# A change to a kernel

A Trainium2 kernel in raw Bass. Each change is traced through the code before it is run; then its result is given, and at the end why.

## The inputs

From the reference program:

~~~python
D_MODEL = 1024
BATCH = 1
SEQ = 512
DEPTH = 2
DEC_BATCH = 1
DEC_SEQ = 32
PAST_LEN = 256
CHUNK = 64
QBLK = 128
RBLK = 16
N_AB = (DEPTH + 1) // 2
N_CD = DEPTH // 2
A_HEADS = 4
A_DK = 128
A_DV = 128
B_HEADS = 4
B_DK = 64
B_DV = 128
B_GATE_RANK = 16
B_GATE_NORM = 16.0
C_HEADS = 8
C_HD = 64
D_HEADS = 8
D_KV_HEADS = 2
D_HD = 64
IDX_HEADS = 4
IDX_DIM = 64
IDX_TOPK_MAX = 256
IDX_SCALE = (IDX_DIM ** -0.5) * (IDX_HEADS ** -0.5)
FFN_HIDDEN = ((8 * D_MODEL // 3 + 255) // 256) * 256
AB_SIZES = (A_HEADS * A_DK, A_HEADS * A_DK, A_HEADS * A_DV, A_HEADS * A_DV,
            B_HEADS * B_DK, B_HEADS * B_DK, B_HEADS * B_DV, B_HEADS * B_DV, B_GATE_RANK)
AB_IN = sum(AB_SIZES)
AB_MIX = A_HEADS * A_DV + B_HEADS * B_DV
CD_SIZES = (C_HEADS * C_HD, C_HEADS * C_HD, C_HEADS * C_HD, C_HEADS,
            D_HEADS * D_HD, D_KV_HEADS * D_HD, D_KV_HEADS * D_HD, IDX_HEADS * IDX_DIM, IDX_DIM, IDX_HEADS)
CD_IN = sum(CD_SIZES)
F32 = jnp.float32
def setup_inputs(seed: int = 0) -> dict:
    key = jax.random.key(seed)
    ks = iter(jax.random.split(key, 32))
    def nrm(shape, scale=1.0, offset=0.0):
        return offset + scale * jax.random.normal(next(ks), shape, dtype=F32)
    return {
        'x_prompt': nrm((BATCH, SEQ, D_MODEL)),
        'x_sample': nrm((DEC_BATCH, DEC_SEQ, D_MODEL)),
        'state_hgrn': nrm((N_AB, DEC_BATCH, A_HEADS, A_DK, A_DV), 0.5),
        'state_gla': nrm((N_AB, DEC_BATCH, B_HEADS, B_DK, B_DV), 1.0),
        'cache_fox_k': nrm((N_CD, DEC_BATCH, PAST_LEN, C_HEADS, C_HD)),
        'cache_fox_v': nrm((N_CD, DEC_BATCH, PAST_LEN, C_HEADS, C_HD)),
        'cache_fox_logf': jax.nn.log_sigmoid(nrm((N_CD, DEC_BATCH, PAST_LEN, C_HEADS), 0.5, 2.0)),
        'cache_dsa_k': nrm((N_CD, DEC_BATCH, PAST_LEN, D_KV_HEADS, D_HD)),
        'cache_dsa_v': nrm((N_CD, DEC_BATCH, PAST_LEN, D_KV_HEADS, D_HD)),
        'cache_dsa_ik': nrm((N_CD, DEC_BATCH, PAST_LEN, IDX_DIM)),
        'norm_mix': nrm((DEPTH, D_MODEL), 0.05, 1.0),
        'norm_ffn': nrm((DEPTH, D_MODEL), 0.05, 1.0),
        'norm_final': nrm((D_MODEL,), 0.05, 1.0),
        'ab_w_in': nrm((N_AB, D_MODEL, AB_IN), D_MODEL ** -0.5),
        'ab_w_out': nrm((N_AB, AB_MIX, D_MODEL), AB_MIX ** -0.5),
        'hgrn_lb_logits': nrm((N_AB + 1, A_HEADS * A_DK), 0.5),
        'hgrn_gnorm': nrm((N_AB, A_DV), 0.05, 1.0),
        'gla_w_gk': nrm((N_AB, B_GATE_RANK, B_HEADS * B_DK), B_GATE_RANK ** -0.5),
        'gla_b_gk': nrm((N_AB, B_HEADS * B_DK), 0.1),
        'gla_gnorm': nrm((N_AB, B_DV), 0.05, 1.0),
        'cd_w_in': nrm((N_CD, D_MODEL, CD_IN), D_MODEL ** -0.5),
        'cd_w_out': nrm((N_CD, CD_MIX, D_MODEL), CD_MIX ** -0.5),
        'fox_f_bias': nrm((N_CD, C_HEADS), 0.1, 2.0),
        'ffn_w_in': nrm((DEPTH, D_MODEL, 2 * FFN_HIDDEN), D_MODEL ** -0.5),
        'ffn_w_out': nrm((DEPTH, FFN_HIDDEN, D_MODEL), FFN_HIDDEN ** -0.5),
    }
def setup_inputs(seed=0):
    import zlib
    import numpy as np
    out = dict(_drawn_inputs(seed))
    spreads = {}
    factors = {}
    for name, (base, spread) in spreads.items():
        noise = np.random.default_rng([zlib.crc32(name.encode()), seed]).standard_normal(out[name].shape)
        drawn = base * np.exp(spread * noise) if base else spread * noise
        out[name] = __import__('jax').numpy.asarray(drawn.astype(out[name].dtype))
    for name, factor in factors.items():
        out[name] = (out[name] * factor).astype(out[name].dtype)
    return out
~~~

## The kernel

This version passes the check below. Parts that the changes do not touch are left out, as marked.

~~~python
from contextlib import ExitStack
import concourse.bass as bass
from concourse import mybir
ALU = mybir.AluOpType
ACT = mybir.ActivationFunctionType
F32 = mybir.dt.float32
F32R = mybir.dt.float32r
BF16 = mybir.dt.bfloat16
U32 = mybir.dt.uint32
AX_X = mybir.AxisListType.X
P = 128
SLOTS = 4
# ... lines 13 to 23 left out
def build(nc, I, O):
    D = I["x_prompt"].shape[2]
    TP = I["x_prompt"].shape[1]
    TS = I["x_sample"].shape[1]
    T = TP + TS
    KT = D // P
    NT = TP // P
    HALF = T // 2
    AH, ADK, ADV = I["state_hgrn"].shape[2:]
# ... lines 33 to 40 left out
    BLK = 32
    MID = BLK // 2 - 1
    NB = TP // BLK
# ... lines 44 to 52 left out
    assert T == (NB + 1) * BLK and TS == BLK and D == 1024 and ADK == ADV == BDV == P and BDK == 64
# ... lines 54 to 80 left out
    NU = len(units)
# ... lines 82 to 85 left out
    c_key, c_query, c_gates = [], [], [[] for _ in units]
# ... lines 87 to 90 left out
    def plan_key(u):
        if u < NU:
# ... lines 93 to 96 left out
    def plan_query(u):
        if u < NU:
            kind, i = units[u]
            unit_chunk(c_query, (AQ if kind == "a" else BQ) + i * P)
# ... lines 101 to 158 left out
    use = [0] * SLOTS
# ... lines 160 to 168 left out
    with ExitStack() as ctx:
# ... lines 170 to 185 left out
        small = sb("small", [P, 128])
        AR = 17408
        arena = sb("arena", [P, AR])
        ps = ctx.enter_context(nc.psum_tensor("ps", [P, 8, 512], F32))
# ... lines 190 to 217 left out
        eps_c = small[:, 0:1]
# ... lines 219 to 227 left out
        rcol = small[:, 44:44 + NT + 1]
# ... lines 229 to 255 left out
        rst = area((NB + 1) * ADV).rearrange("p (n v) -> p n v", n=NB + 1)
# ... lines 257 to 263 left out
        cm = small[:, 1:25]
        lb, oml = small[:, 25:29], small[:, 29:33]
        tail_, ee = small[:, 33:33 + NB + 1], small[:, 50:50 + NB + 1]
        ex = [small[:, 67 + 17 * r:84 + 17 * r] for r in range(2)]
        tx = sb("tx", [P, 2, NB + 1])
# ... lines 269 to 271 left out
        r_kt, r_ktm, r_att, r_attm, r_w, r_r, r_intra, r_o, r_ors, r_tm, r_ot, m0_out = (sem(n) for n in (
            "keys_turned", "keys_copied", "att_done", "att_masked", "update_done", "state_done", "intra_done", "o_done",
            "o_rstd", "o_normed", "o_turned", "m0_out"))
        rss = [small[:, 101 + 5 * e:106 + 5 * e] for e in range(2)]
        def unit(u):
            kind, i = units[u]
            if kind == "a":
                return kind, i, [(0, P, i * ADV, i)], s0h[:, i, :]
            return kind, i, [(e * BDK, BDK, (AH + 2 * i + e) * ADV, AH + 2 * i + e) for e in range(2)], s0g[:, i, :]
        heads_before, UD, UA = ([sum(n[kind] for kind, _ in units[:u]) for u in range(NU + 1)]
# ... lines 282 to 330 left out
        nmx, psums, rec = (small[:, 9 + 8 * n:17 + 8 * n].rearrange("p (r j) -> p r j", j=2) for n in range(3))
        fb = small[:, 49:49 + CH]
# ... lines 333 to 345 left out
        NX = len(groups)
# ... lines 347 to 405 left out
        def _(pool):
# ... lines 407 to 416 left out
            ch.add(pool.memset(small[:, :], 0.0))
            ch.link(pool.memset(ones[:, :], 1.0))
            for t in (ident, identb):
                pool.affine_select(out=t[:, :], in_=t[:, :], compare_op=ALU.not_equal, fill=1.0, base=0,
                                   pattern=[[-1, P]], channel_multiplier=1).then_inc(s_const, 1)
            pool.memset(eps_c, EPS).then_inc(s_const, 1)
# ... lines 423 to 435 left out
            ch.link(pool.affine_select(out=matt[:, :], in_=matt[:, :], compare_op=ALU.is_ge, fill=0.0, base=0,
                                       pattern=[[1, P]], channel_multiplier=-1))
            mv = matt[:, :].rearrange("p (b l) -> p b l", l=BLK)
            pool.affine_select(out=mv, in_=mv, compare_op=ALU.is_ge, fill=0.0, base=0,
# ... lines 440 to 446 left out
            pool.affine_select(out=caus, in_=caus, compare_op=ALU.is_ge, fill=NEG, base=0, pattern=[[-1, P]], channel_multiplier=1)\
                .then_inc(s_m1c, 1)
            pool.memset(mb[0][0:CHUNK, CHUNK:P], NEG).then_inc(s_m1c, 1)
            for b in range(3):
                ins = pool.affine_select(out=sel[0:96], in_=sel[0:96], compare_op=ALU.not_equal, fill=1.0, base=-32 * b,
# ... lines 452 to 469 left out
        def _(act):
# ... lines 471 to 489 left out
            def rms(n, b=6):
                act.wait_ge(s_ss, n + 1)
                act.wait_ge(s_const, 3)
                if n < 4:
                    ch.link(act.activation(two(rstd), ps[:, b:b + 2, 0:HALF], ACT.Ln, bias=eps_c, scale=1.0 / D))
                    act.activation(rstd, rstd, ACT.Exp, scale=-0.5).then_inc(s_rs, 1)
                if n in (2, 4):
                    for m, i0, i1 in token_tiles:
                        ins = act.activation(rcol[0:m, i0:i1], ps[0:m, b, HALF + i0:HALF + i1], ACT.Ln if n == 2 else ACT.Sqrt,
                                             bias=eps_c[0:m], scale=1.0 / D)
# ... lines 500 to 514 left out
            def ffn_part(l, cb, itp, hx, n, last=False):
                with act.Fori(0, n // 2) as i:
                    it = itp + i
                    for k in range(4):
                        hi(cb + k + LEAD, it)
                        if k % 2 == 0:
                            wait_freed(act, cb + k, it)
                            act.activation(fsig[:, k // 2, :], fg[:, k // 2, :], ACT.Sigmoid).then_inc(f_sig, 1)
# ... lines 523 to 530 left out
                else:
                    with act.Fori(0, 2) as i:
                        for k in range(4):
                            hi(cb + 2 * n + k + LEAD, itp + i)
            def ffn(l):
                with act.Fori(0, 2) as part:
                    ffn_part(l, C_F[l], part * 6, part * PART, PART)
                ffn_part(l, C_F[l] + 48, 0, 0, FT - 2 * PART, last=True)
            for c in range(LEAD):
                hi(c)
            first_norm()
            hp = [LEAD]
            def ahead(c):
                while hp[0] <= c + LEAD:
                    hi(hp[0])
                    hp[0] += 1
            def key_gates(u):
                kind, i, hs, s0 = unit(u)
                c0, d0 = c_key[u], UD[u]
                ahead(c0)
                act.wait_ge(u_dve, d0)
                if kind == "a":
                    wait_done(act, c0)
                    act.activation(two(t1), pair(c0), ACT.Sigmoid).then_inc(frees(c0), 1)
                    act.wait_ge(u_dve, d0 + 2)
                    act.activation(t2, t2, ACT.Ln).then_inc(u_act, 1)
                else:
                    act.wait_ge(gk_done, i + 1)
                    ch.link(act.activation(two(t1), pair(("gk", u)), ACT.Abs, bias=pc("bgk", i)))
                    ch.link(act.activation(t1, t1, ACT.Exp, scale=-1.0))
                    act.activation(t1, t1, ACT.Ln, bias=ones[:, 0:1]).then_inc(u_act, 1)
            def decays(u):
                kind, a0, d0 = units[u][0], UA[u], UD[u]
                scale = 1.0 if kind == "a" else 1.0 / 16.0
                act.wait_ge(u_dve, d0 + PRE[kind] + 5)
                act.activation(ex[u % 2], ee, ACT.Exp, scale=scale).then_inc(u_act, 1)
                act.activation(tx[:, u % 2, :], tail_, ACT.Exp, scale=scale).then_inc(u_act, 1)
                act.activation(t3, t2, ACT.Exp, scale=scale).then_inc(u_act, 1)
                act.wait_ge(u_act, a0 + (5 if kind == "a" else 4))
                act.activation(t2, t2, ACT.Exp, scale=-scale).then_inc(u_act, 1)
            def query_gate(u):
                ahead(c_query[u])
                if units[u][0] == "a":
                    wait_done(act, c_query[u])
                    act.activation(two(t4), pair(c_query[u]), ACT.Sigmoid).then_inc(u_act, 1)
# ... lines 576 to 581 stand in the diff
            def turned_keys(u):
                act.wait_ge(r_kt, u + 1)
                if u > 0:
                    act.wait_ge(r_w, NW * u)
                for b in range(2):
                    act.activation(ktm[:, 2 * b:2 * b + 2, :], ps[:, 4 + b, 0:2 * P].rearrange("p (i k) -> p i k", k=P), ACT.Copy)\
                       .then_inc(r_ktm, 1)
                act.activation(ktm[0:TS, NT, :], ps[0:TS, 5, 2 * P:3 * P], ACT.Copy).then_inc(r_ktm, 1)
            def states(u):
                kind, i, hs, s0 = unit(u)
                act.wait_ge(state_final, 2 * (u + 1))
                for ko, kz, vc, hd in hs:
                    for out, n in (("p_", NB - 1), ("s_", NB)):
                        dst = O[out + "hgrn"][0, 0, hd] if kind == "a" else O[out + "gla"][0, 0, hd - AH]
                        act.dma_start(dst, rst[ko:ko + kz, n, :]).then_inc(m0_out, 16)
            def head_out(u, e):
                h = heads_before[u] + e
                act.wait_ge(r_o, h + 1)
                if h > 0:
                    act.wait_ge(r_ors, h)
                ob = obank(e)
                for t in range(NT):
                    ins = act.activation(osq[:, t * P:(t + 1) * P], ps[:, ob, t * P:(t + 1) * P], ACT.Square, accum_out=rss[e][:, t:t + 1])
                ch.link(ins)
                ch.link(act.activation(osq[0:TS, 0:P], ps[0:TS, ob + 1, 0:P], ACT.Square, accum_out=rss[e][0:TS, NT:NT + 1]))
                for m, i0, i1 in token_tiles:
                    r = rss[e][0:m, i0:i1]
                    ins = act.activation(r, r, ACT.Sqrt, bias=eps_c[0:m], scale=1.0 / ADV)
                ins.then_inc(r_ors, 1)
            def head_hi(u, e):
                h = heads_before[u] + e
                wait_freed(act, ("turn", u, e))
                act.activation(oh[:, unit(u)[2][e][3], :], osb, ACT.Copy).then_inc(o_hi, 1)
            def take_values(c0, v0):
                for c in range(c0, c0 + 4):
                    ahead(c)
                wait_done(act, c0 + 3)
                for i in range(NT):
                    act.activation(val[:, i, v0:v0 + 512], ps[:, 4 + i, :], ACT.Copy).then_inc(s_val, 1)
                act.activation(val[0:TS, NT, v0:v0 + 512], ps[0:TS, 2 * (jof[c0] % 2), :], ACT.Copy).then_inc(frees(c0), 1)
            act.wait_ge(s_lb, 2)
            act.activation(cm[:, 4:12], cm[:, 4:12], ACT.Exp).then_inc(s_lb, 1)
            take_values(0, 0)
            ahead(C_LR)
            wait_done(act, C_LR)
# ... lines 627 to 632 left out
            for u in range(NU):
# ... lines 634 to 636 left out
                if u + 1 < NU:
# ... lines 638 to 640 left out
                for step in (head_out, out_gate) if u + 1 < NU else (out_gate, head_out):
                    step(u, 0)
                states(u)
                if last(u):
                    head_out(u, 1)
                    head_hi(u, 0)
                    out_gate(u, 1)
            head_hi(NU - 1, last(NU - 1))
# ... lines 649 to 674 left out
            def take_keys(dst, n, base):
                for i in range(NT + 1):
                    m = P if i < NT else TS
                    act.wait_ge(k_turned, base + i + 1)
                    act.activation(dst[0:m, i, 0:n], ps[0:m, 4 + i % 4, 0:n], ACT.Copy).then_inc(k_taken, 1)
                act.wait_ge(k_taken, base + NT + 1)
            def attention(dsa):
                X0, PX = NX * dsa, 5 * dsa
                def exps(x):
                    act.wait_ge(at_mx, X0 + x + 1)
                    if x >= 4:
                        act.wait_ge(at_t, X0 + x - 3)
# ... lines 687 to 690 left out
                def copy_turned(s):
                    x = 2 * s
                    act.wait_ge(at_t, X0 + x + 1)
                    if s >= 1:
                        act.wait_ge(at_v, X0 + x - 1)
# ... lines 696 to 703 left out
                def outputs(x):
                    pi = pairs_end.index(x)
                    act.wait_ge(at_v, X0 + x + 1)
                    b = ps[:, 6 + (PX + pi) % 2, :]
                    if pi < 4:
                        act.activation(oh[:, 4 * dsa + pi, 0:TP], b, ACT.Copy).then_inc(at_h, 1)
                    else:
                        act.activation(oh[:, 4 * dsa:4 * dsa + 4, TP:T], b[:, 0:4 * TS].rearrange("p (t n) -> p t n", t=4), ACT.Copy)\
                           .then_inc(at_h, 1)
                for x in range(4):
                    exps(x)
                for s in range(NS + 1):
                    if s < NS:
                        copy_turned(s)
                    if 2 * s - 1 in pairs_end:
                        outputs(2 * s - 1)
# ... lines 720 to 793 left out
        def _(pe):
# ... lines 795 to 798 left out
            def job(c, xs, it=0, n=KT, M=P, ready=None, ks=None, begin=True, end=True):
                if begin:
                    pe.wait_ge(lo_done, c + 1 + 4 * it)
                    wait_pair(jof[c], 2 * it)
                s, b = c % SLOTS, 2 * (jof[c] % 2)
                ks = ks or list(range(n))
                for k in ks:
                    if ready is not None:
                        ready(k)
                    for a, (w, x) in enumerate(PASSES):
                        for h in range(2):
                            mm = pe.matmul(ps[0:M, b + h, 0:HALF], w[:, s, k * M:(k + 1) * M],
                                           xs[x][:, k, h * HALF:(h + 1) * HALF],
                                           start=(begin and k == ks[0] and a == 0), stop=(end and k == ks[-1] and a == 2))
                if end:
                    mm.then_inc(chunk_done, 1)
# ... lines 815 to 852 left out
            def ffn_part(l, cb, itp, hx, n, first=False, last=False):
                xr = xready(1 + 2 * l)
                if first:
                    job(cb, (xh, xl), itp, ready=xr)
                    norm(1 + 2 * l)
                    for k in range(1, 4):
                        job(cb + k, (xh, xl), itp, ready=xr)
                with pe.Fori(int(first), n // 2) as i:
                    for k in range(4):
                        job(cb + k, (xh, xl), itp + i, ready=xr)
                if last and l == 0:
                    turn_caches()
                with pe.Fori(0, 2) as i:
                    for k in range(4):
                        job(cb + 2 * n + k, (oh, ol), itp + i, n=n, ready=lambda k: pe.wait_ge(f_lo, FT * l + hx + k + 1))
# ... lines 868 to 871 left out
            def out_projection(c0, ready, m0=0):
                for m in range(m0, KT):
                    job(c0 + m, (oh, ol), ready=ready)
# ... lines 875 to 892 left out
            def key_jobs(u):
                kind, i, hs, s0 = unit(u)
# ... lines 895 to 899 left out
                        mm = pe.matmul(ps[:, 2 * (j % 2) + h, 0:HALF], wgk[:, i * P:(i + 1) * P],
                                       lrT[:, h * HALF:(h + 1) * HALF], start=True, stop=True)
                    mm.then_inc(gk_done, 1)
                job(c_key[u], (xh, xl))
            def at(b, n0, n1):
                k = int(n0 >= 2 * P)
                return ps[:, b + k, n0 - 2 * P * k:n1 - 2 * P * k]
            def scores(u, e, b):
                ko, kz, vc, hd = unit(u)[2][e]
                for t in range(NT + 1):
                    n0, n1 = t * P, min(T, (t + 1) * P)
                    mm = pe.matmul(at(b, n0, n1)[0:n1 - n0], kp[ko:ko + kz, u % 2, n0:n1], qp[ko:ko + kz, u % 2, n0:n1],
                                   start=True, stop=True)
                mm.then_inc(r_att, 1)
            def turn_and_score(u):
                pe.wait_ge(u_dve, UD[u + 1])
                if u > 0:
                    pe.wait_ge(r_r, (NB + 1) * u)
                else:
                    pe.wait_ge(s_val, NT + 2)
                for t in range(NT + 1):
                    n = P if t < NT else TS
                    b, o = (4, t * P) if t < 2 else (5, (t - 2) * P)
                    mm = pe.transpose(ps[0:n, b, o:o + P], kp[:, u % 2, t * P:t * P + n], ident[:, :])
                mm.then_inc(r_kt, 1)
                if u == 0:
                    pe.wait_ge(s_val, 2 * NT)
                scores(u, 0, 6)
                if last(u):
                    wait_pair(jof["score", u])
                    scores(u, 1, 2 * (jof["score", u] % 2))
            def update(u, n, out):
                for ko, kz, vc, hd in unit(u)[2]:
                    q = n % 4 * BLK
                    mm = pe.matmul(out[ko:ko + kz], ktm[q:q + BLK, n // 4, ko:ko + kz], val[q:q + BLK, n // 4, vc:vc + ADV],
                                   start=True, stop=True)
                return mm
            def updates(u):
                wait_freed(pe, C_BV)
                pe.wait_ge(r_ktm, 3 * (u + 1))
                pe.wait_ge(r_attm, 3 * (u + 1))
                for q in range(4):
                    for t in range(NT):
                        mm = update(u, 4 * t + q, ps[:, 4 + q, t * P:(t + 1) * P])
                    mm.then_inc(r_w, 1)
# ... lines 945 to 958 stand in the diff
                        mm = pe.matmul(out, att[0:n1 - n0, e, n0:n1], val[0:n1 - n0, t, vc:vc + ADV],
                                       start=(t % NT == 0), stop=False, skip_group_check=True)
                    if e:
                        mm.then_inc(r_intra, 1)
                        pe.wait_ge(r_intra, units[u][1] + 1)
                    for n in range(1, NB + 1):
                        t, o = n // 4, n % 4 * BLK
                        st = rst[ko:ko + kz, n - 1, :] if n < NB else s0[ko:ko + kz, :]
                        mm = pe.matmul(ps[o:o + BLK, ob + t // NT, t % NT * P:(t % NT + 1) * P],
                                       q2[ko:ko + kz, u % 2, n * BLK:(n + 1) * BLK], st,
                                       start=False, stop=True, skip_group_check=True, tile_position=(ko, o))
                    mm.then_inc(r_o, 1)
            def turn_outputs(u, e):
                j = jof["turn", u, e]
                pe.wait_ge(r_tm, 2 * (heads_before[u] + e + 1))
                wait_pair(j)
                for t in range(NT + 1):
                    n0, n1 = t * P, min(T, (t + 1) * P)
                    mm = pe.transpose(at(2 * (j % 2), n0, n1), ktm[0:n1 - n0, t, :], ident[0:n1 - n0, 0:n1 - n0])
                mm.then_inc(r_ot, 1)
            X0 = (xh, xl)
            pe.wait_ge(s_part, 2)
            tm_section(0, AH * ADV, ready=xready(0))
            job(C_LR, X0, M=RANK)
            pe.wait_ge(s_m0in, 64)
            key_jobs(0)
            job(c_query[0], X0)
            pe.wait_ge(s_val, NT)
            tm_section(C_BV, BH * BDV)
            for u in range(NU):
                more, g = u + 1 < NU, list(c_gates[u])
# ... lines 990 to 1001 stand in the diff
                    turn_outputs(u, e)
            job(C_O0 + 1, (oh, ol), ks=heads, end=False)
            pe.wait_ge(o_lo, KT)
            for c in (C_O0, C_O0 + 1):
                job(c, (oh, ol), ks=[unit(NU - 1)[2][0][3]], begin=False)
            out_projection(C_O0, lambda k: None, 2)
            ffn(0)
            def turn_idx(cols4):
                for n, (c0, m) in enumerate(cols4):
                    for i in range(NT + 1):
                        b, o = 4 + 2 * n + i // 2 if i < NT else 5 + 2 * n, (i % 2) * P if i < NT else 2 * P
                        w_ = P if i < NT else TS
                        mm = pe.transpose(ps[0:m, b, o:o + w_], stage[0:w_, i, c0:c0 + m], ident[0:w_, 0:w_])
                mm.then_inc(i_turned, 1)
            def scores(n):
                if n == 0:
                    pe.wait_ge(i_out, 8)
                    pe.wait_ge(lf_out, 3)
                q0, m = ((n + 1) * P, P) if n < 3 else (TP, TS)
                for h in range(4):
                    if n > 0:
                        pe.wait_ge(sc_relu, 4 * (n - 1) + h + 1)
                    r0, a = (h % 2) * IDX, h // 2
                    q = iqT[r0:r0 + IDX, a, q0:q0 + m]
                    if n < 3:
                        mm = pe.matmul(ps[0:m, 4 + h, 0:nks[n]], q, ikT[r0:r0 + IDX, 0:nks[n]], start=True, stop=True)
                    else:
                        pe.matmul(ps[0:m, 4 + h, 0:PAST], q, ikc[r0:r0 + IDX, :], start=True, stop=True)
                        mm = pe.matmul(ps[0:m, 4 + h, PAST:KS], q, ikT[r0:r0 + IDX, TP:T], start=True, stop=True)
                    mm.then_inc(sc_done, 1)
            def attention(dsa):
                X0, PX = NX * dsa, 5 * dsa
                v, vc_ = (dv, dvc) if dsa else (cv, cvc)
                def heads_of(x):
                    h, tiles = groups[x]
                    out = []
                    for k in ([h] if tiles is not None else range(4 * h, 4 * h + 4)):
                        t, e = k // 2, k % 2
                        r = slice(e * HD, (e + 1) * HD)
                        c0 = e * HD if dsa else k * HD
                        out.append((k, t, e, kT[r, 0 if dsa else t, :], dkc[r, :] if dsa else ckc[r, t, :], slice(c0, c0 + HD), 32 * (k % 4)))
                    return out
                def masks(x):
                    h, tiles = groups[x]
# ... lines 1046 to 1066 left out
                def logits(s):
                    pair_x = (2 * s, 2 * s + 1)
                    pe.wait_ge(at_m, X0 + 2 * s + 2)
# ... lines 1070 to 1088 left out
                def turn(x):
                    pe.wait_ge(at_p, X0 + x + 1)
# ... lines 1091 to 1140 left out
            def turn_keys(src, base):
                for i in range(NT + 1):
                    n = P if i < NT else TS
                    if i == NT:
                        pe.wait_ge(k_taken, base + 1)
# ... lines 1146 to 1154 left out
            job(C_CK[0], X1)
            pe.wait_ge(tb_out, NT)
            turn_idx([(0, P), (P, P)])
            job(C_CK[1], X1)
# ... lines 1159 to 1166 left out
            job(C_CK[2], X1)
            scores(0)
            job(C_CK[3], X1)
            scores(1)
            job(C_CQ[0], X1)
            scores(2)
            job(C_CQ[1], X1)
# ... lines 1174 to 1176 left out
            job(C_CQ[2], X1)
            job(C_CQ[3], X1)
# ... lines 1179 to 1190 left out
            job(C_DK, X1)
            for t in range(4):
                job(C_DQ[t], X1)
# ... lines 1194 to 1217 left out
        def _(dve):
# ... lines 1219 to 1284 left out
                        dve.tensor_tensor(fgk, fgk, fsig[:, k, :], ALU.mult).then_inc(f_mul, 1)
                        dve.wait_ge(f_mul, h * 2 - 1)
                        dve.tensor_tensor(fgk, fgk, rstd[:, :], ALU.mult).then_inc(f_mul, 1)
                        wait_done(dve, u, it)
                        dve.wait_ge(f_mul, h * 2)
                        dve.tensor_tensor(two(fh[:, k, :]), two(fgk), pair(u), ALU.mult).then_inc(frees(u), 1)
                        dve.wait_ge(f_hi, h)
                        hid = bass.ds(i * 2 + k, 1)
                        dve.tensor_tensor(ol[:, hid, :], fh[:, k:k + 1, :], oh[:, hid, :].bitcast(F32), ALU.subtract)\
                           .then_inc(f_lo, 1)
                if last and l == 0:
                    take_caches()
                if last:
                    add_back(2 * l + 2, cb + 2 * n)
                    return
                with dve.Fori(0, 2) as i:
                    for k in range(4):
                        c = cb + 2 * n + k
                        wait_done(dve, c, itp + i)
                        xv = xT[:, bass.ds(i * 4 + k, 1), :].rearrange("p k (h t) -> p (k h) t", h=2)
                        dve.tensor_tensor(xv, pair(c), xv, ALU.add).then_inc(frees(c), 1)
            def ffn(l):
                with dve.Fori(0, 2) as part:
                    ffn_part(l, C_F[l], part * 6, part * PART, PART)
                ffn_part(l, C_F[l] + 48, 0, 2 * PART, FT - 2 * PART, last=True)
            first_norm()
            blocks = lambda ap: ap.rearrange("p (n l) -> p n l", l=BLK)
            c3 = lambda ap: ap.rearrange("p (n o) -> p n o", o=1)
            def key_gates(u):
                kind, i, hs, s0 = unit(u)
                c0, d0, a0 = c_key[u], UD[u], UA[u]
                if kind == "a":
                    wait_freed(dve, c0)
                    dve.tensor_scalar(t2, t1, oml[:, i:i + 1], lb[:, i:i + 1], ALU.mult, ALU.add).then_inc(u_dve, 1)
                    dve.wait_ge(u_dve, d0 + 1)
                    dve.tensor_scalar(t1, t2, -1.0, 1.0, ALU.mult, ALU.add).then_inc(u_dve, 1)
                else:
                    key = ("gk", u)
                    dve.wait_ge(u_act, a0 + 1)
                    dve.tensor_scalar(two(t4), pair(key), pc("bgk", i), 0.0, ALU.add, ALU.min).then_inc(frees(key), 1)
                    wait_freed(dve, key)
                    dve.tensor_tensor(t2, t4, t1, ALU.subtract).then_inc(u_dve, 1)
            def decays(u):
                kind, d0, a0, p = units[u][0], UD[u], UA[u], PRE[units[u][0]]
                dve.wait_ge(u_act, a0 + 1)
                dve.wait_ge(u_dve, d0 + p)
                dve.wait_ge(s_m0c, 2)
                dve.tensor_tensor_scan(t3, smask[:, :], t2, 0.0, ALU.mult, ALU.add).then_inc(u_dve, 1)
                dve.wait_ge(u_dve, d0 + p + 1)
                b = blocks(t3)
                mid, end = b[:, :, MID:MID + 1], b[:, :, BLK - 1:BLK]
                dve.tensor_tensor(blocks(t2), b, mid.broadcast_to([P, NB + 1, BLK]), ALU.subtract).then_inc(u_dve, 1)
                dve.tensor_tensor(c3(tail_), end, mid, ALU.subtract).then_inc(u_dve, 1)
                dve.tensor_copy(c3(ee), mid).then_inc(u_dve, 1)
                dve.wait_ge(u_dve, d0 + p + 4)
                dve.tensor_tensor(ee[:, 1:NB], ee[:, 1:NB], tail_[:, 0:NB - 1], ALU.add).then_inc(u_dve, 1)
            def keys(u):
                if u >= 2:
                    dve.wait_ge(r_o, heads_before[u - 1])
                dve.wait_ge(u_act, UA[u + 1])
                if units[u][0] == "a":
                    dve.tensor_tensor(kp[:, u % 2, :], t1, t2, ALU.mult).then_inc(u_dve, 1)
                else:
                    wait_done(dve, c_key[u])
                    dve.tensor_tensor(two(kp[:, u % 2, :]), two(t2), pair(c_key[u]), ALU.mult).then_inc(frees(c_key[u]), 1)
            def queries(u):
                r, cq = u % 2, c_query[u]
                wait_done(dve, cq)
                if units[u][0] == "a":
                    dve.wait_ge(u_act, UA[u] + 2)
                    dve.tensor_tensor(two(qp[:, r, :]), two(t4), pair(cq), ALU.mult).then_inc(frees(cq), 1)
                    wait_freed(dve, cq)
                    dve.tensor_tensor(qp[:, r, :], qp[:, r, :], t3, ALU.mult).then_inc(q_decayed, 1)
                    dve.wait_ge(q_decayed, units[u][1] + 1)
                else:
                    dve.scalar_tensor_tensor(out=two(qp[:, r, :]), in0=pair(cq), scalar=BDK ** -0.5, in1=two(t3),
                                             op0=ALU.mult, op1=ALU.mult).then_inc(frees(cq), 1)
                    wait_freed(dve, cq)
                dve.tensor_tensor(blocks(q2[:, r, :]), blocks(qp[:, r, :]), c3(ex[r]).broadcast_to([P, NB + 1, BLK]), ALU.mult)\
                   .then_inc(u_dve, 1)
            def out_gate(u, e):
                c = c_gates[u][e]
                dve.wait_ge(gate_sig, heads_before[u] + e + 1)
                dve.tensor_tensor(two(gate[:, e, :]), two(gate[:, e, :]), pair(c), ALU.mult).then_inc(frees(c), 1)
            def mask_scores(u, e):
                dve.wait_ge(r_att, heads_before[u] + e + 1)
                pm = matt[:, :].bitcast(U32)
                tiles = lambda ap: ap.rearrange("p (i l) -> p i l", l=P)
                b0 = 2 * (jof["score", u] % 2) if e else 6
                for b in range(2):
                    dve.copy_predicated(tiles(att[:, e, 2 * b * P:2 * (b + 1) * P]),
                                        pm.rearrange("p (o l) -> p o l", o=1).broadcast_to([P, 2, P]),
                                        tiles(ps[:, b0 + b, 0:2 * P])).then_inc(att_parts if e else r_attm, 1)
                dve.copy_predicated(att[0:TS, e, TP:T], pm[0:TS, 0:TS], ps[0:TS, b0 + 1, 2 * P:2 * P + TS])\
                   .then_inc(frees(("score", u)) if e else r_attm, 1)
            def states(u):
                for n in range(NB):
                    dve.wait_ge(r_w, NW * u + min(n + 1, 4))
                    w = ps[:, 4 + n % 4, n // 4 * P:(n // 4 + 1) * P]
                    if n == 0:
                        dve.tensor_copy(rst[:, 0, :], w).then_inc(r_r, 1)
                    else:
                        dve.wait_ge(r_r, (NB + 1) * u + n)
                        dve.scalar_tensor_tensor(out=rst[:, n, :], in0=rst[:, n - 1, :], scalar=ex[u % 2][:, n:n + 1], in1=w,
# ... lines 1389 to 1395 stand in the diff
                    dve.tensor_scalar(rst[:, n, :], rst[:, n, :], tx[:, u % 2, n:n + 1], None, ALU.mult).then_inc(state_final, 1)
            def head_norm(u, e):
                h, ob = heads_before[u] + e, obank(e)
                dve.wait_ge(r_ors, h + 1)
                dve.wait_ge(r_w, NW * (u + 1))
                for m, i0, i1 in token_tiles:
                    r = rss[e][0:m, i0:i1]
                    ch.add(dve.reciprocal(r, r))
                dve.wait_ge(dve_s, ch.n)
                if e:
                    dve.wait_ge(r_ot, h)
                by_value = lambda ap: ap.rearrange("p (t v) -> p t v", v=ADV)
                r = rss[e][:, 0:NT].rearrange("p (t o) -> p t o", o=1).broadcast_to([P, NT, ADV])
                dve.tensor_tensor(ktm[:, 0:NT, :], by_value(ps[:, ob, :]), r, ALU.mult).then_inc(r_tm, 1)
                dve.tensor_scalar(ktm[0:TS, NT, :], ps[0:TS, ob + 1, 0:P], rss[e][0:TS, NT:NT + 1], None, ALU.mult).then_inc(r_tm, 1)
            def head_gate(u, e):
                h, key = heads_before[u] + e, ("turn", u, e)
                dve.wait_ge(r_ot, h + 1)
                dve.wait_ge(o_lo, h)
                wait_freed(dve, c_gates[u][e])
                gn, b0 = pc("ga" if units[u][0] == "a" else "gb"), 2 * (jof[key] % 2)
                for b, n0, n1 in split:
                    ins = dve.scalar_tensor_tensor(out=osb[:, n0:n1], in0=ps[:, b0 + b, 0:n1 - n0], scalar=gn, in1=gate[:, e, n0:n1],
                                                   op0=ALU.mult, op1=ALU.mult)
                    if b == 0:
                        ch.add(ins)
                ins.then_inc(frees(key), 1)
            def head_lo(u, e):
                h = heads_before[u] + e
                dve.wait_ge(o_hi, h + 1)
                hd = unit(u)[2][e][3]
                wait_freed(dve, ("turn", u, e))
                dve.tensor_tensor(ol[:, hd, :], osb, oh[:, hd, :].bitcast(F32), ALU.subtract).then_inc(o_lo, 1)
            l0, l1 = par[:, prow["lb0"]:prow["lb0"] + 4], par[:, prow["lb1"]:prow["lb1"] + 4]
            ch.link(dve.tensor_tensor(cm[:, 0:4], l0, l1, ALU.max))
            dve.tensor_tensor(cm[:, 4:8], l0, cm[:, 0:4], ALU.subtract).then_inc(s_lb, 1)
            dve.tensor_tensor(cm[:, 8:12], l1, cm[:, 0:4], ALU.subtract).then_inc(s_lb, 1)
            dve.wait_ge(s_lb, 3)
            ch.link(dve.tensor_tensor(cm[:, 12:16], cm[:, 4:8], cm[:, 8:12], ALU.add))
            ch.link(dve.reciprocal(cm[:, 16:20], cm[:, 12:16]))
            ch.link(dve.tensor_tensor(lb, cm[:, 4:8], cm[:, 16:20], ALU.mult))
            ch.link(dve.tensor_scalar(oml, lb, -1.0, 1.0, ALU.mult, ALU.add))
            dve.wait_ge(chunk_done, 4)
            ch.link(dve.memset(att, 0.0))
            key_gates(0)
            decays(0)
            keys(0)
            queries(0)
            dve.wait_ge(s_m0in, 64)
            for u in range(NU):
                if u > 0:
                    head_gate(u - 1, last(u - 1))
                mask_scores(u, 0)
                if last(u):
                    mask_scores(u, 1)
                if u > 0:
                    head_lo(u - 1, last(u - 1))
# ... lines 1453 to 1458 stand in the diff
                    keys(u + 1)
# ... lines 1460 to 1467 stand in the diff
                    head_norm(u, 1)
                    out_gate(u, 1)
            head_gate(NU - 1, last(NU - 1))
            head_lo(NU - 1, last(NU - 1))
            add_back(1, C_O0)
            ffn(0)
            def logf_and_cum():
                dve.wait_ge(tb_out, NT)
                wait_freed(dve, C_M1)
                dve.wait_ge(s_m1in, 16 * 8)
                for m, i0, i1 in token_tiles:
                    bias = fb[0:m].rearrange("p (o n) -> p o n", o=1).broadcast_to([m, i1 - i0, CH])
                    dve.tensor_tensor(lf_z[0:m, i0:i1], stage[0:m, i0:i1, OFG - P:TBW - P], bias, ALU.add).then_inc(lf_biased, 1)
                for n, (m, i0, i1) in enumerate(token_tiles):
                    dve.wait_ge(lf_abs, n + 1)
                    dve.scalar_tensor_tensor(out=lft[0:m, i0:i1], in0=lf_z[0:m, i0:i1], scalar=0.0, in1=lf_a[0:m, i0:i1],
                                             op0=ALU.min, op1=ALU.subtract).then_inc(lf_ready, 1)
                dve.wait_ge(lf_out, 3)
                for n0, n1 in ((0, TP), (TP, W)):
                    ch.link(dve.tensor_tensor_scan(lf_cum[:, n0:n1], ones[0:CH, 0:1].broadcast_to([CH, n1 - n0]), lf[:, n0:n1], 0.0,
                                                   ALU.mult, ALU.add))
                ch.link(dve.tensor_scalar(lf_cum, lf_cum, -1.0, None, ALU.mult))
                dve.wait_ge(s_m1c, 3)
                for b in range(3):
                    part = cp[32 * b:32 * b + CH, :]
                    ins = dve.tensor_copy(part, lf_cum)
                    if b < 2:
                        ch.link(ins)
                        ch.link(dve.tensor_tensor(lf_cum, lf_cum, part, ALU.subtract))
                    else:
                        ins.then_inc(cp_done, 1)
            def add_scores(n):
                m = P if n < 3 else TS
                i = n + 1
                for h in range(4):
                    w_ = stage[0:m, i, 5 * IDX + h:5 * IDX + h + 1]
                    dve.wait_ge(sc_relu, 4 * n + h + 1)
                    r = relu[0:m, h, 0:nks[n]]
                    if h == 0:
                        dve.tensor_scalar(idx[n][0:m, :], r, w_, None, ALU.mult).then_inc(sc_acc, 1)
                    else:
                        dve.wait_ge(sc_acc, 4 * n + h)
                        dve.scalar_tensor_tensor(out=idx[n][0:m, :], in0=r, scalar=w_, in1=idx[n][0:m, :], op0=ALU.mult, op1=ALU.add)\
                           .then_inc(sc_acc, 1)
            def mask_later(n):
# ... lines 1513 to 1526 left out
            def attention(dsa):
                X0, PX = NX * dsa, 5 * dsa
                def maxima(x):
                    dve.wait_ge(at_l, X0 + x + 1)
# ... lines 1531 to 1533 left out
                def sums(x):
                    dve.wait_ge(at_e, X0 + x + 1)
                    n = len(groups[x][1] or [NT])
                    dve.reciprocal(rec[:, x % 4, 0:n], psums[:, x % 4, 0:n]).then_inc(at_r, 1)
                def copy_turned(s):
                    x = 2 * s + 1
                    dve.wait_ge(at_t, X0 + x + 1)
                    if s >= 1:
                        dve.wait_ge(at_v, X0 + x - 1)
# ... lines 1543 to 1550 left out
                def outputs(x):
                    pi = pairs_end.index(x)
                    dve.wait_ge(at_h, PX + pi + 1)
                    b = ps[:, 6 + (PX + pi) % 2, :]
                    if pi < 4:
                        o, hh = ol[:, 4 * dsa + pi, 0:TP], oh[:, 4 * dsa + pi, 0:TP]
                    else:
                        o, hh = ol[:, 4 * dsa:4 * dsa + 4, TP:T], oh[:, 4 * dsa:4 * dsa + 4, TP:T]
                        b = b[:, 0:4 * TS].rearrange("p (t n) -> p t n", t=4)
                    dve.tensor_tensor(o, b, hh.bitcast(F32), ALU.subtract).then_inc(at_o, 1)
# ... lines 1561 to 1565 left out
                for s in range(NS + 1):
# ... lines 1567 to 1575 left out
                    if 2 * s - 1 in pairs_end:
                        outputs(2 * s - 1)
# ... lines 1578 to 1585 left out
            def rounds(tiles, n):
                for r in range(n):
                    for step in (largest, replace):
                        for tile in tiles:
                            step(tile)
# ... lines 1591 to 1639 left out
    arrays, I, O = {}, {}, {}
# ... lines 1641 to 1643 left out
        I[name] = nc.dram_tensor(f"in_{name}", a.shape, mybir.dt.from_np(a.dtype), kind="ExternalInput").ap()
# ... lines 1645 to 1656 left out
~~~

## The check

Each version is built for the chip and then run in the instruction-level simulator with its race detector on. The run must end, and the outputs must be finite and agree with the reference within bounds. A version can fail by a data race, a semaphore race, a deadlock, NaN or inf, wrong values, a read of memory that it has not written, or a refusal by the build. The simulator fills memory that was never written with NaN and refuses most reads of bytes that still belong to an earlier tile. The race detector takes semaphore waits and drains, with what follows from them, as order. Queue order serves between TensorE's matmuls and transposes, except in the row-tile case below; on another engine it does not order a compute instruction's write after an earlier compute instruction's read, whatever the distance. It also counts as data races, when nothing orders them, two engines on one PSUM bank and 32-partition quadrant, reads included; two matmuls from different row tiles of one tiling mode into one bank and quadrant; and two Pool instructions in which different Q7 cores both read or both write the same 16 partitions, the cores being counted from each operand's start partition. A wait on an engine's compute instruction covers its earlier compute instructions. Most reads of SBUF or PSUM bytes last written under another tensor's name are refused, padding included.

## Change 1, to the kernel above

~~~diff
--- before.py
+++ after.py
@@ -576,6 +576,7 @@
             def out_gate(u, e):
                 c = c_gates[u][e]
                 ahead(c)
+                act.activation(small[:, 111:112], eps_c, ACT.Sigmoid)
                 act.wait_ge(o_lo, heads_before[u])
                 wait_done(act, c)
                 act.activation(two(gate[:, e, :]), pair(c), ACT.Sigmoid).then_inc(gate_sig, 1)
@@ -945,14 +946,13 @@
             def outputs(u):
                 kind, i, hs, s0 = unit(u)
                 base = (NB + 1) * u
-                pe.wait_ge(r_r, base + NB - 3)
-                update(u, NB, ps[:, 4, 0:P]).then_inc(r_w, 1)
+                pe.wait_ge(r_r, base + NB - 2)
+                update(u, NB, ps[:, 5, P:2 * P]).then_inc(r_w, 1)
                 pe.wait_ge(r_r, base + NB)
                 for e, (ko, kz, vc, hd) in enumerate(hs):
                     ob = obank(e)
                     if e:
                         wait_freed(pe, ("score", u))
-                        pe.wait_ge(r_r, base + NB + 1)
                     for t in range(NT + 1):
                         n0, n1 = t * P, min(T, (t + 1) * P)
                         out = ps[0:n1 - n0, ob + t // NT, t % NT * P:(t % NT + 1) * P]
@@ -990,12 +990,15 @@
                 turn_and_score(u)
                 if more:
                     key_jobs(u + 1)
+                else:
+                    job(g.pop(0), X0)
                 updates(u)
-                job(c_query[u + 1] if more else g.pop(0), X0)
-                outputs(u)
-                if not more:
+                if more:
+                    job(c_query[u + 1], X0)
+                else:
                     heads = [k for k in range(KT) if k != unit(u)[2][0][3]]
                     job(C_O0, (oh, ol), ready=lambda k: pe.wait_ge(o_lo, KT - 1), ks=heads, end=False)
+                outputs(u)
                 for e in range(last(u) + 1):
                     if g:
                         job(g.pop(0), X0)
@@ -1389,7 +1392,7 @@
                                                  op0=ALU.mult, op1=ALU.add).then_inc(r_r, 1)
             def final_states(u):
                 dve.wait_ge(r_w, NW * u + 5)
-                dve.scalar_tensor_tensor(out=rst[:, NB, :], in0=unit(u)[3], scalar=ex[u % 2][:, NB:NB + 1], in1=ps[:, 4, 0:P],
+                dve.scalar_tensor_tensor(out=rst[:, NB, :], in0=unit(u)[3], scalar=ex[u % 2][:, NB:NB + 1], in1=ps[:, 5, P:2 * P],
                                          op0=ALU.mult, op1=ALU.add).then_inc(r_r, 1)
                 dve.wait_ge(r_r, (NB + 1) * (u + 1))
                 for n in (NB - 1, NB):
@@ -1453,6 +1456,8 @@
                     dve.wait_ge(m0_out, 32 * heads_before[u])
                 if u + 1 < NU:
                     key_gates(u + 1)
+                else:
+                    out_gate(u, 0)
                 states(u)
                 if u + 1 < NU:
                     decays(u + 1)
@@ -1460,8 +1465,9 @@
                 final_states(u)
                 if u + 1 < NU:
                     queries(u + 1)
-                for step in (head_norm, out_gate) if u + 1 < NU else (out_gate, head_norm):
-                    step(u, 0)
+                head_norm(u, 0)
+                if u + 1 < NU:
+                    out_gate(u, 0)
                 if last(u):
                     head_gate(u, 0)
                     head_lo(u, 0)
~~~

### Trace

1. The hunks, in order.
- ACT `out_gate`: a new `act.activation(small[:, 111:112], eps_c, ACT.Sigmoid)`. It reads `small[:, 0:1]`, writes column 111, and has no wait and no increment.
- PE `outputs`: the sample update moves from `ps[:, 4, 0:P]` to `ps[:, 5, P:2 * P]`, and its wait goes from `base + NB - 3` to `base + NB - 2` on `r_r`.
- PE `outputs`: the wait `r_r >= base + NB + 1` for `e = 1` is removed.
- PE loop, last unit only: the first gate job moves before `updates(u)`, and the partial `C_O0` job moves before `outputs(u)`.
- DVE `final_states`: `in1` follows the update to bank 5.
- DVE loop, last unit only: `out_gate(u, 0)` moves before `states(u)`.
- DVE loop: `head_norm(u, 0)` comes first, then `out_gate(u, 0)` for the other units, which is their old order.

2. Numbers. T = 544, NB = 16, NT = 4, KT = 8. There are four "a" units with one head each and two "b" units with two heads each, so NU = 6 and there are 8 heads. `r_r` gains 17 per unit. `r_w` gains 4 in `updates` and 1 in `outputs`, so NW is 5.

3. Does the new update collide with `states` in bank 5? `states` reads bank `4 + n % 4`, so bank 5 is read at n = 1, 5, 9, 13. Step n raises `r_r` to `base + n + 1`, so n = 13 gives `base + 14 = base + NB - 2`. For u = 0 the wait is 14 and for u = 5 it is 99. The later steps n = 14 and 15 read banks 6 and 7. `pe.wait_ge(r_r, base + NB - 2)` closes it.

4. Other users of bank 5. ACT `turned_keys` reads bank 5 and is covered by `pe.wait_ge(r_ktm, 3 * (u + 1))` in `updates`. `final_states` reads after `r_w >= NW * u + 5`. The next unit's transposes into banks 4 and 5 wait for `r_r >= (NB + 1) * u`, which includes that read. `start=True` clears only the written-bits, and every update is a one-matmul group. For n = 16, q = 0, so the write comes from row tile 0. The earlier bank 5 writes came from row tile 32 and are ordered through `r_w`, `states` and `r_r`.

5. What did the removed wait guard? `r_r = base + 17` marks the end of the `final_states` read of PSUM. It stood only before `e = 1`, which fits `obank(1)` touching bank 4, the old place of the update. The definition of `obank` is left out. The printed lines write and read two banks per head:
- `out = ps[0:n1 - n0, ob + t // NT, t % NT * P:(t % NT + 1) * P]` at t = 4 gives `ps[0:32, ob + 1, 0:P]`.
- `head_out` and `head_norm` read `ps[0:TS, ob + 1, 0:P]`.

Banks 0 to 3 belong to the job pairs (`b = 2 * (jof[c] % 2)`), which keep running around `outputs`. That leaves banks 4 to 7 for two heads of two banks each. Head 0 writes with only `r_r >= base + NB` in the passing code, while bank 4 was still to be read by `final_states`. Head 0 therefore uses banks 6 and 7, and head 1 uses banks 4 and 5.

6. Follow head 1 for a "b" unit. PE issues the update into `ps[:, 5, 128:256]` and increments `r_w` to `5u + 5`. It waits for `base + 16`, runs head 0, passes `wait_freed(pe, ("score", u))` and starts the head 1 matmuls. At t = 4 it writes `ps[0:32, 5, 0:128]`, and at n = 16 it writes the same place again. DVE `final_states` reads `ps[:, 5, 128:256]` on all 128 partitions, quadrant 0 included. The columns differ. The Trainium skill, page "PSUM — Partial Sum Buffer", states that two engines on one bank and quadrant collide even at disjoint columns, and the check counts this as a race.

7. Does a remaining wait order that read before the PE write? The waits are tested in turn.
- `r_r >= base + 16` is met by `states` n = 15, which comes before `final_states`.
- `("score", u)` is freed by the last copy of `mask_scores(u, 1)`, before `states(u)` on DVE.
- `r_intra` is PE's own semaphore and comes after the t = 4 write.
- Jobs between `updates` and `outputs` wait on `lo_done`, a pair release and `o_lo`. For a unit that is not last, the pair of `c_query[u + 1]` is freed by an earlier job's consumer. `queries(u + 1)` comes after `final_states(u)` but frees only later jobs. For the last unit, `o_lo >= 7` is a DVE event from `head_lo`.

If any of these needed `final_states(u)`, it would need `r_w >= 5u + 5`, which PE issues only afterwards. Between the update and the head 1 matmuls, no wait reaches past `base + 16`. In the other direction, `final_states` waits only for the update, not for `r_o`. The DVE read and the PE write on bank 5, quadrant 0 are unordered at the first "b" unit, on every schedule. The move took the read out of bank 4 and put it in head 1's second bank.

8. The moved `C_O0` job: can `o_lo >= 7` be met before `outputs(5)`? The partial job leaves out one head, `unit(u)[2][0][3]`, and the closing job after `o_lo >= KT` adds that one head, so the last unit is an "a" unit. The seventh increment is `head_lo(4, last(4))`, at the top of DVE's trip u = 5. It needs `r_ot` from `turn_outputs(4)`, `r_att` from `turn_and_score(5)` and ACT's `head_hi`, whose place inside the loop is left out. None of the printed ones depends on `outputs(5)`. The pair release for `C_O0` comes from consumers at or before DVE `out_gate(5, 0)`, which now precedes `states(5)`.

9. The earlier gate job of the last unit. ACT `out_gate(5, 0)` waits for `o_lo >= 7` and the job. DVE `states(5)` now follows `gate_sig >= 8`. PE `updates(5)` needs `r_ktm` from ACT `turned_keys(5)`, whose call lies in the left-out lines before the `(out_gate, head_out)` step. ACT runs `out_gate` before `head_out` for the last unit, so `gate_sig` does not depend on `r_o`. The printed lines form no cycle, and in any case this comes after both "b" units.

10. The new ACT instruction. `eps_c` is written by Pool with an `s_const` increment, and ACT has passed `s_const >= 3` in `rms` or `first_norm` long before. Column 111 lies past `rss[1] = small[:, 106:111]`, and no printed line reads it. It is written eight times by ACT with no direct wait between the writes. Each write is followed by the gate sigmoid with `gate_sig`. DVE waits on `gate_sig`, and later ACT waits on DVE results such as `o_lo`. A wait on an ACT compute instruction covers its earlier compute instructions, so a chain is likely. A same-engine repeat write without that chain would also be a data race.

11. Weighing. The build meets no new illegal operand. The bank 5 conflict of steps 6 and 7 is unordered on every schedule and is met at the first "b" unit, before the last unit's reordering. It rests on `obank(1) = 4`, which is derived from the bank budget and the removed wait and is not printed. The column 111 writes rank below it and fall in the same class. The forecast is a data race on PSUM bank 5 between the `final_states` read and the head 1 matmuls.

Verdict before the run: it fails with a data race (chance of passing: 7 in 100).

### Result

The version failed with a data race.

~~~text
PsumBankConflict: PSUM bank conflict (core 0): DVE READ(ps) and the earlier PE WRITE(ps) both use PSUM bank 5, partitions 0-31, and nothing orders them: the earlier instruction is PE instruction #602 and engine DVE is only synchronized with PE instructions through #576.
Prior Instruction I-3139 :  PE Matmult out=[dt.float32@ps_set+2560:[[4096, 32], [1, 128]]] in=[dt.float32@arena_set+4736:[[17408, 32], [1, 128]], dt.float32@arena_set+10208:[[17408, 32], [1, 32]]] start_tensor_calc=True stop_tensor_calc=False tile_size=(32, 32) tile_position=(0, 0)  update:S[intra_done]++1
Current Instruction I-10722 : DVE TensorScalarPtr wait:S[update_done]>=5 out=[dt.float32@arena_set+14016:[[17408, 128], [1, 128]]] in=[dt.float32@arena_set+8896:[[17408, 128], [1, 128]], dt.float32@small_set+83:[[128, 128], [1, 1]], dt.float32@ps_set+2688:[[4096, 128], [1, 128]]] op0=AluOpType.mult reverse0=False op1=AluOpType.add reverse1=False apply_transpose=False is_tensor_scalar_addr=False is_scalar_tensor_tensor=True is_tensor_tensor_scan=False negate_second_output=False  update:S[state_done]++1
~~~

## Trying a fix

Steps 6 and 7 found it. The PE write at `ps_set+2560` is head 1's t = 4 tile in bank 5; the DVE read at 2688, behind `update_done` >= 5, is `final_states(0)`. Only bank 5 needs `r_r >= base + NB + 1`, so the wait belongs before t = 4.

~~~diff
--- before.py
+++ after.py
@@ -955,4 +955,6 @@
                         wait_freed(pe, ("score", u))
                     for t in range(NT + 1):
+                        if e and t == NT:
+                            pe.wait_ge(r_r, base + NB + 1)
                         n0, n1 = t * P, min(T, (t + 1) * P)
                         out = ps[0:n1 - n0, ob + t // NT, t % NT * P:(t % NT + 1) * P]
~~~

The 17th `r_r` increment of the unit comes from the `final_states` read, so the t = 4 write and the later n = 16 write follow it. Tiles t = 0 to 3 touch bank 4, last read by `states` at n = 12. The passing code had this wait earlier, so no cycle is likely. Column 111 writes look chained through `gate_sig` and the turned outputs. The last unit's reordering, with left-out lines, remains the main risk. Chance of passing: 85 in 100.

The patched version passed the check.

The run confirms that the wait before `t == NT` orders the bank 5 pair and that nothing else in the change fails the check; the patched version was not run on a chip. It cures the fault with a real order. It puts back part of the removed wait: head 1's t = 4 tile and its state matmuls follow the PSUM read of `final_states`, while tiles 0 to 3 need not. That the column 111 writes are chained was partly a guess at left-out ACT lines.

## Why change 1 failed

The rule comes from the check: two engines may not use one PSUM bank and quadrant unordered, whatever the columns. In the original kernel the update lay in bank 4, also head 1's, and `pe.wait_ge(r_r, base + NB + 1)` held all of head 1 until the `final_states` read had finished.

The Trainium skill, "PSUM — Partial Sum Buffer", states that such accesses collide at disjoint columns too, so a chip would raise `PSUM_COLLISION` and could read wrong data when they overlap in time (not run).

The trace in hindsight. Steps 6 and 7 decided it, and they hold: head 1's second bank against the moved update, with no wait past `base + 16`.

Step 5 inferred `obank(1) = 4` without its definition; offset 2560 for `ob + 1` confirms it. `update_done>=5` shows that the first two-head unit is u = 0, which the trace left open.

Steps 8 and 9 rested on left-out ACT loop lines, and step 10 on a likely chain of waits. The patched version keeps the last-unit reordering and the column 111 write, so the checker objects to neither there. It also keeps the update in bank 5 with its wait of `base + NB - 2`, as step 3 found safe.

To carry over. When a matmul output moves to free columns of another PSUM bank, or a wait around it is dropped, list every access to that bank and quadrant, reads included, and count second banks such as `ob + 1`. Then find what orders each pair of accesses that come from two different engines.
